# Transformer layer with gated recurrence, top-k sparse attention and gated feed-forward

A Trainium2 kernel in Tile, and a series of changes to it. Each change is traced through the code, then its result is given.

Weights stream from DRAM through `raw` tiles, and Scalar and Vector split each matmul weight into a rounded part and a remainder, so that `mm3` forms a product from three matmuls. Generators in `Side` lanes advance between matmuls and carry norms, transposes and block sums beside the main stream. The feed-forward part runs as a list of `Unit` steps: seven block products per group accumulate in PSUM banks named V, Y and A, `give` stores the results in `d_r`, and the down projection loads them again. Short-lived 2 KiB tiles come from `heap`, which draws on the 38-slot "heap" pool first and on the "stay" pool later. Semaphores follow from the tile accesses, and a tile's slot is free again once all of its accessors are done.

## The inputs

The reference program's inputs, by name, type and shape:

~~~text
x: float32 [1, 512, 2048]
c: float32 [1, 2048]
w_ada: float32 [1, 2048, 12288]
b_ada: float32 [1, 12288]
w_in: float32 [1, 2048, 9040]
lb_logits: float32 [1, 1024]
g_hg: float32 [1, 1024]
w_pa: float32 [1, 1024, 2048]
g_cq: float32 [1, 512]
g_ckv: float32 [1, 256]
w_uq: float32 [1, 512, 4096]
w_iq: float32 [1, 512, 1024]
w_uv: float32 [1, 16, 256, 64]
w_pb: float32 [1, 1024, 2048]
w_out: float32 [1, 2048, 2048]
ln1_g: float32 [1, 2048]
ln1_b: float32 [1, 2048]
w_gate: float32 [1, 2048, 5632]
w_up: float32 [1, 2048, 5632]
w_down: float32 [1, 5632, 2048]
ln2_g: float32 [1, 2048]
ln2_b: float32 [1, 2048]
~~~

## The kernel

This version passes the check below. Parts that the changes do not touch are left out, as marked.

~~~python
import math
from contextlib import ExitStack
import concourse.bass as bass
import concourse.tile as tile
from concourse import mybir
from concourse._compat import with_exitstack
FT = mybir.dt.float32
FR = mybir.dt.float32r
U8 = mybir.dt.uint8
AF = mybir.ActivationFunctionType
OP = mybir.AluOpType
P = 128
D = 2048
T = 512
NT = T // P
KD = D // P
DEPTH = 1
CHUNK = 64
HGH = 8
QR = 512
KVL = 256
SAH = 16
SAV = 64
IDH = 16
IDD = 64
DFF = 5632
NF = DFF // P
NSEL = 128
F_MIN = 1e-6
ALPHA = (2 * DEPTH) ** 0.25
C_CQ, C_KI = 4096, 4864
C_GA, C_GB = 4944, 6992
WA = QR + KVL
NEG = -1e30
TAKEN = -3e38
FAR = 1e33
NRAW = 5
NW = 4
NHEAP = 38
NSTAY = 14
NPRE = 4
NSMALL = 14
PART = 4
NPART = NF // PART
EARLY = {3 + h + 4 * i: ("e", h, 4 * i) for i in range(4) for h in range(4) if h + 4 * i < 13}
EARLY[1] = ("v", 0, 0)
LATE = {h - 1: ("e", h, 12) for h in (1, 2, 3)}
AHEAD = 4
OUT_STAY = (0, 1, 2, 3)
def first_keys():
    ks = [EARLY[k] for k in sorted(EARLY)]
    ks += [("v", 0, i) for i in range(1, 8)] + [("ki", 0, 0), ("ki", 0, 1)]
    for p in range(4):
        ks.append(("iq", p))
        ks += [("g", 0, 2 * p), ("g", 0, 2 * p + 1)]
    for h in range(HGH):
        ks += [("q", h, i) for i in range(2) if h >= 4]
        if h < 4:
            ks += [("vg"[h // 2], 1, 4 * (h % 2) + i) for i in range(4)]
        else:
            ks += [(g, h - 4, i) for g in ("ga", "gb") for i in range(2)]
        ks += [("f", h, i) for i in range(2) if h >= 4]
        if h in LATE:
            ks.append(LATE[h])
    for j in range(4, KD):
        ks += [(g, j, i) for g in ("ga", "gb") for i in range(2)]
    ks += [("uv", 0), ("uv", 1)]
    ks += [("uq", h) for h in range(SAH)]
    ks += [("pa", j) for j in range(AHEAD)]
    for j in range(KD):
        ks += [("pb", j)] + [("pa", j + AHEAD)] * (j + AHEAD < KD)
    stay = [("out", 3, i) for i in OUT_STAY]
    for c in range(4):
        for i in range(8):
            ks += [("out", c, i)] * (("out", c, i) not in ks)
            if c in (1, 2) and i % 4 == 3:
                ks.append(stay.pop(0))
    return ks
def down_keys():
    def down(n):
        return [("down", f, c) for c in range(4) for f in (2 * n, 2 * n + NP2)]
# ... lines 82 to 86 left out
SEVEN = ("p1", "q7", "r6", "p2", "q5", "q4", "p3")
DOWN_SEVEN = ("p1", "q7", "r6", "q5", "p3", "p2", "q4")
NP2 = NF // 2
def block_keys():
    return [(kind, f, i) for f in range(NF) for kind in ("gate", "up") for i in range(2)]
def stream_keys():
    return first_keys() + block_keys() + down_keys()
@with_exitstack
def layer_kernel(ctx, tc, ws, wa, wada, xt, x, cin, bada, lbl, ghg, gcq, gckv, ln1c, lnrow, ident, lvm, dist, out):
    nc = tc.nc
    mmul = nc.tensor.matmul
    cp = ctx.enter_context(tc.tile_pool(name="const", bufs=1))
    wp = ctx.enter_context(tc.tile_pool(name="weights", bufs=NW))
    bp = ctx.enter_context(tc.tile_pool(name="big", bufs=8))
    hp = tc.alloc_tile_pool(name="heap", bufs=NHEAP, side="right")
    pp = ctx.enter_context(tc.tile_pool(name="psum", bufs=8, space=bass.MemoryType.PSUM))
    dp = ctx.enter_context(tc.tile_pool(name="dram", bufs=1, space=bass.MemoryType.DRAM))
    ctx.enter_context(tc.manual_schedule())
    def heap(name, dt=FT, w=T):
        return hp.tile([P, w], dt, name=name, tag="h")
    def passing(name, dt=FT):
        return xp.tile([P, 4, T], dt, name=name, tag="x")
    def big(name, dt=FR):
        return bp.tile([P, 4, T], dt, name=name, tag="big")
    def bank(name):
        return pp.tile([P, T], FT, name=name, tag="ps")
    id_t = cp.tile([P, P], FT, name="id_t")
    one_t = cp.tile([P, P], FT, name="one_t")
    lvm_t = cp.tile([P, 7, 256], U8, name="lvm_t")
    idm_t = cp.tile([P, T], U8, name="idm_t")
    bada_t = cp.tile([P, 96], FT, name="bada_t")
    ada = cp.tile([P, 96], FT, name="ada")
    ada1 = cp.tile([P, 96], FT, name="ada1")
    lb_t = cp.tile([P, DEPTH, HGH], FT, name="lb_t")
    ghg_t = cp.tile([P, HGH], FT, name="ghg_t")
    gcq_t = cp.tile([P, QR // P], FT, name="gcq_t")
    gckv_t = cp.tile([P, KVL // P], FT, name="gckv_t")
    ln1c_t = cp.tile([P, 2, KD], FT, name="ln1c_t")
    eps6 = cp.tile([P, 1], FT, name="eps6")
    eps5 = cp.tile([P, 1], FT, name="eps5")
    idxw = cp.tile([P, NT, IDH], FT, name="idxw")
    lbc = cp.tile([P, HGH], FT, name="lbc")
    lb1 = cp.tile([P, HGH], FT, name="lb1")
    cond = cp.tile([P, D], FT, name="cond", tag="row")
    nc.sync.dma_start(cond[:1], cin)
    nc.scalar.dma_start(bada_t, bada)
    nc.gpsimd.memset(one_t, 1.0)
    nc.gpsimd.memset(eps6, 1e-6)
    nc.gpsimd.memset(eps5, 1e-5)
    spread = [bank(f"cond{i}") for i in range(4)]
    for i in range(4):
        mmul(spread[i], one_t[:1], cond[:1, i * T:(i + 1) * T], start=True, stop=True)
    for i in range(4):
        nc.scalar.activation(cond[:, i * T:(i + 1) * T], spread[i], AF.Silu)
    for n in range(28):
        mmul(spread[n % 4][:, :P], one_t, one_t, start=True, stop=True)
    del spread
    class Side:
        def __init__(self):
            self.lanes = []
            self.count = 0
        def add(self, lane, gen):
            while len(self.lanes) <= lane:
                self.lanes.append([])
            self.lanes[lane].append(gen)
        def step(self):
            for lane in self.lanes:
                while lane:
                    try:
                        next(lane[0])
                        break
                    except StopIteration:
                        lane.pop(0)
        def drain(self, lane):
            while self.lanes[lane]:
                try:
                    next(self.lanes[lane][0])
                except StopIteration:
                    self.lanes[lane].pop(0)
    side = Side()
    def mm(*a, **k):
        mmul(*a, **k)
        side.count += 1
        if side.count % 12 == 0:
            W.split_to(W.due)
            side.step()
    def mm3(ps, ahi, alo, bhi, blo, first, last, f=None, **k):
        f = f or mm
        f(ps, ahi, bhi, start=first, stop=False, **k)
        f(ps, ahi, blo, start=False, stop=False, **k)
        f(ps, alo, bhi, start=False, stop=last, **k)
    def ada_dot(raw, j, n, parts):
        init = bada_t[:, j:j + 1] if n == 0 else ada[:, j:j + 1]
        w = D // parts
        nc.vector.tensor_tensor_reduce(raw, raw, cond[:, n * w:n * w + w], scale=1.0, scalar=init,
                                       op0=OP.mult, op1=OP.add, accum_out=ada[:, j:j + 1])
    keys = first_keys()
    at_row = {k: n for n, k in enumerate(stream_keys())}
    ada_rest = [(j, half) for blk in (2, 4, 3, 5) for j in range(blk * 16, blk * 16 + 16) for half in range(2)]
    first_ada = keys.index(("v", 0, 2))
    entries = []
    for k in range(KD):
        parts = 1 if 0 < k < 12 else 4
        dots = [("a", j, n, parts) for n in range(parts) for j in (16 + k, k)]
        if k:
            entries += dots + [("x", k), ("A", k)]
        else:
            entries += dots[:-2] + [("A", k), ("x", k)] + dots[-2:]
        if k in EARLY:
            entries.append(("w", keys.index(EARLY[k])))
    for i in range(len(EARLY), len(keys)):
        entries.append(("w", i))
        if i >= first_ada and ada_rest:
            entries.append(("a",) + ada_rest.pop(0) + (2,))
            if keys[i][0] in ("ga", "gb") and keys[i][1] >= 6 and ada_rest:
                entries.append(("a",) + ada_rest.pop(0) + (2,))
    assert not ada_rest
    place_of = {e: n for n, e in enumerate(entries)}
    def split(src, hi, lo, engine=nc.vector):
        nc.scalar.activation(hi, src, AF.Copy)
        engine.tensor_sub(lo, src, hi.bitcast(FT))
    class Stream:
# ... lines 209 to 228 left out
        def load_to(self, e):
            while self.ndma < len(self.entries):
                kind = self.entries[self.ndma]
                pool, most = self.room(kind)
                if self.ndma >= e and sum(self.room(self.entries[n])[0] == pool for n in self.raw) >= most:
                    break
                if pool == "big":
                    r = big("rawb", FT).rearrange("p a b -> p (a b)")
                elif pool in ("heap", "xk"):
                    r = heap("raws")
                else:
                    r = wp.tile([P, 1024], FT, name="raw", tag="raw", bufs=NRAW)
                if kind[0] == "w":
                    nc.sync.dma_start(r, ws[at_row[self.keys[kind[1]]]])
                elif kind[0] == "x":
                    nc.sync.dma_start(r, xt[kind[1]])
                elif kind[0] == "A":
                    nc.sync.dma_start(r[:, :WA], wa[kind[1]])
                else:
                    w = D // kind[3]
                    nc.sync.dma_start(r, wada[kind[1]][:, kind[2] * w:kind[2] * w + w])
                self.raw[self.ndma] = r
                self.ndma += 1
        def round_to(self, goal):
            while self.nhi <= min(goal, len(self.entries) - 1):
# ... lines 254 to 260 left out
                else:
                    r = self.raw[e]
                    key = self.keys[kind[1]] if kind[0] == "w" else kind
                    if key[0] in self.scale:
                        self.scale[key[0]](r, key)
                    place = self.held.get(key, self.pair)
                    dst = place()
                    n = WA if kind[0] == "A" else 1024
# ... lines 269 to 272 left out
                    for src, hi, lo in cuts:
                        nc.scalar.activation(hi, src, AF.Copy)
                    self.cuts[e] = cuts
                    self.ready[kind] = dst
                self.nhi += 1
                self.load_to(0)
        def split_to(self, goal):
            self.round_to(goal)
            while self.nlo <= min(goal, len(self.entries) - 1):
                e = self.nlo
                for src, hi, lo in self.cuts.pop(e, ()):
                    nc.vector.tensor_sub(lo, src, hi.bitcast(FT))
                self.raw.pop(e, None)
                self.nlo += 1
                self.load_to(0)
        def pair(self):
            return (wp.tile([P, 1024], FR, name="whi", tag="whi"), wp.tile([P, 1024], FR, name="wlo", tag="wlo"))
        def get(self, *key, ahead=2):
            at = self.place_of["w", self.keys.index(key)]
            goals = [at]
            for e in range(at + 1, len(self.entries)):
                if len(goals) > ahead:
                    break
                if self.entries[e][0] == "w" and self.keys[self.entries[e][1]] not in self.held:
                    goals.append(e)
            if len(goals) <= ahead and not any(e[0] == "w" and self.keys[e[1]] not in self.held for e in self.entries[at + 1:]):
                goals.append(len(self.entries) - 1)
            self.round_to(goals[-1])
            self.split_to(at)
            self.due = goals[-1]
            return self.ready.pop(self.entries[at])
    W = Stream(keys, entries)
    hT_hi, hT_lo = [], []
    def hh(k):
        return hT_hi[k // 4][:, k % 4], hT_lo[k // 4][:, k % 4]
    acc = [bank(f"a{i}") for i in range(6)]
    early = {}
    for dst, src in ((id_t, ident), (lb_t, lbl), (ghg_t, ghg), (gcq_t, gcq), (gckv_t, gckv), (ln1c_t, ln1c)):
        nc.gpsimd.dma_start(dst, src)
    late = []
    def keep(key, ps):
        if key not in early:
            early[key] = heap("early")
            nc.scalar.activation(early[key], ps, AF.Copy)
        else:
            nc.vector.tensor_add(early[key], early[key], ps)
    def keep_late():
        while late:
            keep(*late.pop(0))
    def early_heads(h, k0, ahead):
        whi, wlo = W.get("e", h, k0, ahead=ahead)
        for i, g in enumerate("qf"):
            ps = bank("early")
            for kk in range(4):
                w = slice((i * 4 + kk) * P, (i * 4 + kk) * P + P)
                mm3(ps, whi[:, w], wlo[:, w], *hh(k0 + kk), kk == 0, kk == 3)
            late.append(((g, h), ps))
    lbm = cp.tile([P, HGH], FT, name="lbm")
    lbs = cp.tile([P, HGH], FT, name="lbs")
    lbe = cp.tile([P, DEPTH, HGH], FT, name="lbe")
    def lower_bounds():
        nc.vector.tensor_copy(lbm, lb_t[:, 0])
        for l in range(1, DEPTH):
            nc.vector.tensor_tensor(lbm, lbm, lb_t[:, l], op=OP.max)
        for l in range(DEPTH):
            nc.vector.tensor_sub(lbe[:, l], lb_t[:, l], lbm)
            nc.scalar.activation(lbe[:, l], lbe[:, l], AF.Exp)
        nc.vector.tensor_copy(lbs, lbe[:, 0])
        for l in range(1, DEPTH):
            nc.vector.tensor_add(lbs, lbs, lbe[:, l])
        nc.vector.reciprocal(lbs, lbs)
        for l in range(DEPTH):
            nc.vector.tensor_mul(lbe[:, l], lbe[:, l], lbs)
        nc.vector.tensor_sub(lbc, lbe[:, 0], lbe[:, 0])
        nc.vector.tensor_scalar(lb1, lbc, -1.0, 1.0, op0=OP.mult, op1=OP.add)
    W.split_to(place_of["A", 0])
    W.round_to(place_of["a", 0, 3, 4])
    for k in range(KD):
        if k % 4 == 0:
            hT_hi.append(big(f"hThi{k // 4}"))
            hT_lo.append(big(f"hTlo{k // 4}"))
        if k == 6:
            lvf = [heap(f"lvf{n}", w=448) for n in range(2)]
            for n in range(2):
                nc.sync.dma_start(lvf[n], lvm[n])
        if k == 12:
            lower_bounds()
        if k == 10:
            for w in range(4):
                nc.gpsimd.tensor_copy(lvm_t[:, :, w * 64:w * 64 + 64], lvf[w // 2].rearrange("p (l n) -> p l n", l=7))
                nc.gpsimd.tensor_copy(idm_t[:, w * P:w * P + P], id_t)
            del lvf
        nc.vector.tensor_scalar_add(ada1[:, 16 + k:17 + k], ada[:, 16 + k:17 + k], 1.0)
        W.split_to(place_of["A", k])
        whi, wlo = W.ready.pop(("A", k))
        hk = W.ready.pop(("x", k))
        hi, lo = hh(k)
        nc.scalar.activation(hk, hk, AF.Identity, scale=ada1[:, 16 + k:17 + k], bias=ada[:, k:k + 1])
        nc.scalar.activation(hi, hk, AF.Copy)
        half = (place_of["x", min(k + 1, KD - 1)] + place_of["A", k] + (k in EARLY)) // 2 + (k == 0)
        W.round_to(half)
        nc.vector.tensor_sub(lo, hk, hi.bitcast(FT))
        for n in range(6):
            mm3(acc[n], whi[:, n * P:(n + 1) * P], wlo[:, n * P:(n + 1) * P], hi, lo, k == 0, k == KD - 1)
        if k == KD - 1:
            raws = [heap(f"c{i}") for i in range(6)]
            for i in range(0, 6, 2):
                nc.scalar.activation(raws[i], acc[i], AF.Copy)
                nc.vector.tensor_copy(raws[i + 1], acc[i + 1])
            del acc
        keep_late()
        if k == 1:
            early_v = W.get(*EARLY[k], ahead=0)
        elif k in EARLY:
            early_heads(*EARLY[k][1:], ahead=2 * (k == KD - 1))
        if k in (1, 2):
            for t in (2 * k - 2, 2 * k - 1):
                ps = bank("early")
                for kk in range(2):
                    hi, lo = hh(kk)
                    s, w = slice(t * P, t * P + P), slice(kk * T, kk * T + T)
                    mm3(ps, hi[:, s], lo[:, s], early_v[0][:, w], early_v[1][:, w], kk == 0, kk == 1)
                late.append((("v", t), ps))
        if k + 1 < KD:
            W.round_to(place_of["A", k + 1])
    keep_late()
    d_cq = dp.tile([6, P, T], FT, name="d_cq")
    cq_hi = [heap(f"cqhi{i}", FR) for i in range(4)]
    cq_lo = [heap(f"cqlo{i}", FR) for i in range(4)]
    def rms_side():
        for idx, g, n in (((0, 1, 2, 3), gcq_t, QR), ((4, 5), gckv_t, KVL)):
            sqs = {i: heap("csq") for i in idx}
            for i in idx:
                nc.scalar.activation(sqs[i], raws[i], AF.Square)
            for i in idx[1:]:
                nc.gpsimd.tensor_add(sqs[idx[0]], sqs[idx[0]], sqs[i])
            yield
            yield
            ps = bank("rms")
            mmul(ps, one_t, sqs[idx[0]], start=True, stop=True)
            yield
            rs = heap("rs")
            nc.scalar.activation(rs, ps, AF.Sqrt, scale=1.0 / n, bias=eps6)
            nc.vector.reciprocal(rs, rs)
            yield
            for i in idx:
                nc.vector.scalar_tensor_tensor(raws[i], raws[i], g[:, i - idx[0]:i - idx[0] + 1], rs, op0=OP.mult, op1=OP.mult)
                if n == QR:
                    split(raws[i], cq_hi[i], cq_lo[i])
                nc.gpsimd.dma_start(d_cq[i], raws[i])
                raws[i] = None
                yield
    side.add(0, rms_side())
    isc = {1: heap("isc1", w=256), 2: heap("isc2", w=384), 3: heap("isc3")}
    far = {}
    kx_hi, kx_lo = heap("kxhi", FR), heap("kxlo", FR)
    def key_side(t):
        h = slice(0, IDD)
        split(t[h], kx_hi[h], kx_lo[h])
        for a in (kx_hi, kx_lo):
# ... lines 433 to 437 left out
        for i in range(NT):
            nc.tensor.transpose(ps[:, i * IDH:(i + 1) * IDH], iw[:IDH, i * P:i * P + P], id_t[:IDH, :IDH])
        nc.scalar.activation(idxw, ps[:, :NT * IDH].rearrange("p (t h) -> p t h", h=IDH), AF.Copy,
                             scale=IDH ** -0.5 * IDD ** -0.5)
    def index_queries(ps, h):
        lo = heap("qilo", FR)
        x = [heap("qi", FR) for e in range(2)]
        half = [slice(0, IDD), slice(IDD, P)]
        for e, s in enumerate(half):
            nc.scalar.activation(x[e][s], ps[s], AF.Copy)
        for e, s in enumerate(half):
            nc.vector.tensor_sub(lo[s], ps[s], x[e][s].bitcast(FT))
# ... lines 450 to 459 left out
        def add(i, n, b):
            w = idxw[:, i, head:head + 1]
            r = heap("relu")
            nc.scalar.activation(r[:, :n], b[:, :n], AF.Relu)
            if head == 0:
                nc.vector.tensor_scalar_mul(isc[i][:, :n], r[:, :n], w)
            else:
                nc.vector.scalar_tensor_tensor(isc[i][:, :n], r[:, :n], w, isc[i][:, :n], op0=OP.mult, op1=OP.add)
# ... lines 468 to 474 left out
    m8 = cp.tile([P, 8], FT, name="m8")
    def topk_side():
# ... lines 477 to 499 left out
        isc.clear()
    def wide_part(banks, kind, grp, i, k0=0):
        whi, wlo = W.get(kind, grp, i)
        for kk in range(2):
            k = 2 * i + kk
            hi, lo = hh(k)
            for t in range(NT):
                s = slice(t * P, (t + 1) * P)
                w = slice(kk * T, kk * T + T)
                mm3(banks[t], hi[:, s], lo[:, s], whi[:, w], wlo[:, w], 2 * i + kk == k0, k == KD - 1)
    def wide_out(banks, kind):
        res = []
        def out():
# ... lines 513 to 533 left out
    def plus(res, ps, part):
        if part is None:
            nc.scalar.activation(res, ps, AF.Copy)
        else:
            nc.vector.tensor_add(res, part, ps)
# ... lines 539 to 559 left out
    d_ya = dp.tile([HGH, P, T], FT, name="d_ya")
    def hgrn_side(h, q, F, v, g):
# ... lines 562 to 575 left out
        for lev in range(7):
            m = 1 << lev
            src = 0, 256 + m
            tgt = m, 256 - m
            def seg(t, start, step):
                return bass.AP(tensor=t.tensor, offset=t.offset + start, ap=[list(t.ap[0]), [step, 2], [2 * m, P // m], [1, m]])
            def end(t, start, step):
                return bass.AP(tensor=t.tensor, offset=t.offset + start, ap=[list(t.ap[0]), [step, 2], [2 * m, P // m], [0, m]])
            qv = qs.rearrange("p (two n m) -> p two n m", two=2, m=m)
# ... lines 585 to 615 left out
        S = heap("S")
# ... lines 617 to 647 left out
    d_gate = dp.tile([2, KD, P, T], FT, name="d_gate")
# ... lines 649 to 655 left out
    for h in range(HGH):
# ... lines 657 to 675 left out
        if h < 4:
            F = early.pop(("f", h))
            nc.scalar.activation(F, F, AF.Sigmoid)
        else:
            F = heap("F")
# ... lines 681 to 698 left out
    for j in range(4, KD):
        if j == 12:
# ... lines 701 to 703 left out
            first = cp.tile([P, 8, 2, P], FT, name="first", tag="row")
# ... lines 705 to 824 left out
    def sum_jobs(groups):
        for g in groups:
            for i in range(1, 5):
                d_sum[g, f"S{i}"] = dp.tile([P, 1040], FT, name="sum_%s_%d" % ("_".join(map(str, g)), i))[:, :1024]
# ... lines 829 to 831 left out
    def add_up(g, dst, src, add):
        nc.gpsimd.dma_start(d_sum[g, dst], block(g, src), **({"accum_op": OP.add} if add else {}))
    jobs = sum_jobs([("gu", n) for n in range(NPRE)])
    jobs += sum_jobs([("dn", n, cc) for n in range(NP2 // 2) for cc in range(2)])
    def more(n):
        for _ in range(min(n, len(jobs))):
            add_up(*jobs.pop(0))
# ... lines 839 to 869 left out
    def yb_side():
        for _ in range(7):
            yb_split()
            yield
# ... lines 874 to 883 left out
    d_row = dp.tile([2, KD, P], FT, name="d_row")
# ... lines 885 to 892 left out
    def gate_row(n, name):
        r = cp.tile([P, D], FT, name=name, tag="row")
        nc.gpsimd.dma_start(r, d_row[n].rearrange("k p -> (k p)").rearrange("(o d) -> o d", o=1).to_broadcast([P, D]))
        return r
    gtm = gate_row(0, "gtm")
    colA = cp.tile([P, KD], FT, name="colA")
    colB = cp.tile([P, KD], FT, name="colB")
# ... lines 900 to 903 left out
    def scaled(gate):
        def f(r, key):
            c = key[1] if key[0] == "out" else key[2]
            g = gate[:, c * T:c * T + T].rearrange("p (o n) -> p o n", o=1).to_broadcast([P, 2, T])
            rv = r.rearrange("p (o n) -> p o n", o=2)
            nc.vector.tensor_mul(rv, rv, g)
        return f
    W.scale["out"] = scaled(gtm)
    def hold_out():
        w = passing("wo", FR)
        return [(w[:, 0], w[:, 1]), (w[:, 2], w[:, 3])]
# ... lines 915 to 932 left out
    hp = ctx.enter_context(tc.tile_pool(name="stay", bufs=NSTAY, side="right", reuse_waits="tile"))
    xp = tc.alloc_tile_pool(name="pass", bufs=6, side="right", reuse_waits="tile")
    st1 = [cp.tile([P, 24], FT, name=f"st{t}", tag=f"st{t}") for t in range(NT)]
    d_z = dp.tile([NT, 4, P, T], FT, name="d_z")
    d_r = {(i, n): dp.tile([P, 2, 2 * P], FT, name=f"d_{i}_{n}") for i in SEVEN for n in range(NP2 // 2)}
    mv1, zt, hraw, second = {}, {}, {}, []
    def ln_scale(st, name):
        mv = cp.tile([P, 8], FT, name=name, tag=name, bufs=4)
# ... lines 941 to 945 left out
    def xin_load(xi, t, c):
        nc.gpsimd.dma_start(xi, x[t * P:t * P + P, c * T:c * T + T])
    def first_raws():
        row = cp.tile([P, D], FT, name="h2row", tag="row")
        return [row[:, c * T:c * T + T] for c in range(4)]
    def finish1(t):
        mv1[t] = mv = ln_scale(st1[t], "mv1")
        s = slice(t * P, t * P + P)
        z = zt.pop(t)
        for c in (2, 3, 0, 1):
            if t == NT - 1 and c < 2:
                nc.scalar.activation(z[:, c], z[:, c], AF.Identity, scale=mv[:, 3:4], bias=mv[:, 4:5])
            else:
                nc.vector.tensor_scalar(z[:, c], z[:, c], mv[:, 0:1], mv[:, 3:4], op0=OP.subtract, op1=OP.mult)
        raws = first_raws() if t == 0 else None
        if t == NT - 1:
            second.append(passing("h22"))
        for _ in range(1 if t < NT - 1 else 3):
            yield
        for pair in (2, 0):
            bs = []
            for c in (pair, pair + 1):
                ps = bank("zt")
                for k in range(4):
                    nc.tensor.transpose(ps[:, k * P:k * P + P], z[:, c, k * P:k * P + P], id_t)
                bs.append((c, ps))
            for c, ps in bs:
                h2 = hraw[t, c] = raws[c] if raws else second[0][:, c - 2] if second and c >= 2 else heap("h2")
                for k in range(4):
                    n = 4 * c + k
                    a, b = h2[:, k * P:k * P + P], ps[:, k * P:k * P + P]
                    nc.scalar.activation(a, b, AF.Identity, scale=colA[:, n:n + 1], bias=colB[:, n:n + 1])
                if t < 2 or c >= 2:
                    v = h2.rearrange("p (k q) -> p k q", k=4)
                    nc.vector.tensor_copy(m_hi[c][:, :, s], v)
                    nc.vector.tensor_sub(m_lo[c][:, :, s], v, m_hi[c][:, :, s].bitcast(FT))
            yield
    sums = {}
    def put(v, hi, lo):
        v = v.rearrange("p (k q) -> p k q", k=4)
        nc.scalar.activation(hi, v, AF.Copy)
        nc.vector.tensor_sub(lo, v, hi.bitcast(FT))
    def block_sums():
        for i in ("R7", "R6", "R5", "R4"):
            raw = {}
            for t in (0, 1):
                for c in range(2):
                    h11, h12, h21, h22 = (hraw.get(at) for at in ((t, c), (t + 2, c), (t, c + 2), (t + 2, c + 2)))
                    if i == "R7":
                        raw[t, c] = h22
                        nc.vector.tensor_sub(h22, h12, h22)
                    elif i == "R6":
                        raw[t, c] = h22
                        nc.vector.tensor_sub(h22, h22, h11)
                    elif i == "R5":
                        raw[t, c] = h12
                        nc.vector.tensor_sub(h12, h11, h12)
                        del hraw[t, c], hraw[t + 2, c]
                    else:
                        raw[t, c] = h21
                        nc.vector.tensor_add(h21, h21, h22)
                        del hraw[t, c + 2], hraw[t + 2, c + 2]
                    del h11, h12, h21, h22
            if i == "R4":
                second.clear()
            if i != "R5":
                sums[i] = [passing(f"{i}_{c}", FR) for c in range(2)]
            for t, c in list(raw):
                s = slice(t * P, t * P + P)
                s2 = slice(t * P + 2 * P, t * P + 3 * P)
                if i == "R5":
                    put(raw.pop((t, c)), m_hi[c][:, :, s2], m_lo[c][:, :, s2])
                else:
                    put(raw.pop((t, c)), sums[i][c][:, :, s], sums[i][c][:, :, s2])
                yield
    def mh(k):
        return m_hi[k // 4][:, k % 4], m_lo[k // 4][:, k % 4]
    def piece(w, n):
        if isinstance(w, list):
            return w[n]
        return w[0][:, n * T:n * T + T], w[1][:, n * T:n * T + T]
    def out_mm(ps, t, i, w, first, last):
        for kk in range(2):
            hi, lo = mh(2 * i + kk)
            s = slice(t * P, t * P + P)
            mm3(ps, hi[:, s], lo[:, s], *piece(w, kk), first and kk == 0, last and kk == 1)
    class Unit:
        def __init__(self, group, i, at=0):
            self.group, self.i, self.at = group, i, at
            self.pair = None
    first = [("gu", n) for n in range(NPRE)]
    steps = [Unit(first[n], i) for n0 in range(0, NPRE, 2) for i in ("p1", "p2") for n in (n0, n0 + 1)]
    steps += [Unit(g, i) for i in ("q7", "r6") for g in first]
    steps += [Unit(g, i) for g in first for i in ("q5", "q4", "p3")]
    for n in range(NPRE, 2 * NP2):
        steps += [Unit(("gu", n), i) for i in SEVEN]
    nsteps = len(steps)
    steps += [Unit(("dn", n, cc), i) for i in DOWN_SEVEN for n in range(NP2 // 2) for cc in range(2)]
    raws = {}
    fetch, adds = {}, {}
    for n in range(NPRE, 2 * NP2):
        s = NPRE * 7 + (n - NPRE) * 7
        for ahead, what in ((8, "11"), (8, "21"), (6, "22"), (4, "12")):
            fetch.setdefault(s - ahead, []).append((("gu", n), what))
        for ahead, what in ((3, "S3"), (3, "S1"), (2, "S2"), (-2, "S4")):
            adds.setdefault(s - ahead, []).append((("gu", n), what))
    for n, u in enumerate(steps):
        if u.group[0] == "dn" or u.group in first:
            fetch.setdefault(max(n - 6, -1 if n < 5 else 0), []).append((u.group, u.i))
    OF = {"p1": "11", "q7": "S3", "r6": "S2", "p2": "12", "q5": "S1", "q4": "22", "p3": "S4"}
    def new_raw():
        return wp.tile([P, 1024], FT, name="raw", tag="raw", bufs=NRAW)
    def fetch_behind(step):
        for group, what in fetch.pop(step, ()):
            if what == "12":
                row = cp.tile([P, D], FT, name="wrow", tag="row")
# ... lines 1062 to 1065 left out
            nc.sync.dma_start(r, block(group, OF.get(what, what)))
    def add_behind(step):
        add = nc.vector.tensor_add
        for g, what in adds.pop(step, ()):
            if what == "S3":
                add(raws[g, "S3"], raws[g, "21"], raws[g, "11"])
            elif what == "S1":
                r = raws[g, "S1"] = raws.pop((g, "21"))
                add(r, r, raws[g, "22"])
            elif what == "S2":
                r = raws[g, "S2"] = raws.pop((g, "11"))
                add(r, r, raws[g, "S1"])
            else:
                r = raws[g, "S4"] = raws.pop((g, "kept"))
                add(r, r, raws.pop((g, "12")))
    def prepare(step):
        if step >= len(steps):
            return
        u = steps[step]
        g = u.group
        r = raws.pop((g, u.i), None)
        if r is None:
            r = raws[g, OF[u.i]]
            if u.i == "r6":
                raws[g, "kept"] = r
            if u.i not in ("p1", "p2"):
                del raws[g, OF[u.i]]
        u.pair = u.place() if hasattr(u, "place") else W.pair()
        if isinstance(u.pair, list):
            for k, (hi, lo) in enumerate(u.pair):
                split(r[:, k * T:k * T + T], hi, lo)
        else:
            split(r, *u.pair)
    for c in range(4):
        if c < 3:
            xs = passing("x")
            for t in range(NT):
                xin_load(xs[:, t], t, c)
            banks = [bank(f"y{t}") for t in range(NT)]
            for i in range(8):
                w = W.get("out", c, i)
                more(1)
                for t in range(NT):
                    out_mm(banks[t], t, i, w, i == 0, i == 7)
        else:
            wl = {i: W.get("out", c, i, ahead=min(2, 7 - i)) for i in range(4)}
        for t in range(NT):
            if c == 3:
# ... lines 1114 to 1120 left out
                if t == NT - 1:
                    fetch_behind(-1)
                for n, i in enumerate(order):
                    if i not in wl:
                        wl[i] = W.get("out", c, i, ahead=min(2, 7 - i))
                    out_mm(ps, t, i, wl[i], n == 0, n == 7)
                    if t == NT - 1 and n in (3, 4, 5):
                        del wl[n + 1]
                        prepare(n - 3)
            else:
                ps, z = banks[t], xs[:, t]
            nc.vector.scalar_tensor_tensor(z, z, ALPHA, ps, op0=OP.mult, op1=OP.add)
            nc.vector.bn_stats(st1[t][:, c * 6:c * 6 + 6], z)
            nc.gpsimd.dma_start(d_z[t, c], z)
            if c == 3:
                side.add(t, finish1(t))
    side.add(NT - 1, block_sums())
    del banks, xs, wl, w, ps, z, gtm
    W.scale.clear()
    def factor(i, k):
        if i[0] == "p":
            c, cols = k // 4 + 2 * (i != "p1"), slice(0, 2 * P) if i != "p3" else slice(2 * P, T)
        elif i == "q5":
            c, cols = k // 4, slice(2 * P, T)
        else:
            s = sums["R" + i[1]][k // 4][:, k % 4]
            return s[:, :2 * P], s[:, 2 * P:]
        return m_hi[c][:, k % 4, cols], m_lo[c][:, k % 4, cols]
    H = 2 * P
    acc, tmp, act, acc_copy = {}, {}, {}, []
    pace = cp.tile([P, 1], FT, name="pace")
    CHAIN = {"p1": "V", "r6": "V", "q5": "V", "p3": "V", "q7": "Y", "q4": "Y", "p2": "A"}
    FRESH = ("p1", "q7", "p2")
    DONE = ("p3", "q4", "p2")
    def gu_product(u):
        n = u.group[1]
        i, name = u.i, CHAIN[u.i]
        if i in FRESH:
            acc[n, name] = bank(name)
        ps = acc[n, name][:, :H]
        whi, wlo = u.pair
        for k in range(8):
            w = slice(k * P, k * P + P)
            mm3(ps, whi[:, w], wlo[:, w], *factor(i, k), i in FRESH and k == 0, k == 7, f=mmul, skip_group_check=True)
            if n < NPRE and k % 4 == 3:
                side.step()
    def gu_use(u):
        n, i = u.group[1], u.i
        p, up = n // 2, n % 2
        ps = acc[n, CHAIN[i]][:, :H]
        t = tmp.setdefault(n, {})
        if i == "p1":
            t["e"] = heap("e")
            nc.scalar.activation(t["e"][:, :H], ps, AF.Copy)
        elif i == "q7":
            t["yv"] = heap("yv")
            nc.scalar.activation(t["yv"][:, :H], ps, AF.Copy)
            acc_copy[:] = [t["yv"][:, :1]]
        elif i == "r6":
            nc.scalar.activation(t["yv"][:, H:], ps, AF.Copy)
        elif i == "p2":
            e = t.pop("e")[:, :H]
            if up:
                nc.vector.tensor_add(e, e, ps)
                nc.vector.tensor_mul(act[p][:, :H], act[p][:, :H], e)
            else:
                a = act[p] = heap("act")
                nc.vector.tensor_add(a[:, :H], e, ps)
                nc.scalar.activation(a[:, :H], a[:, :H], AF.Silu)
        elif i == "q5":
            vq = heap("vq")[:, :H]
            t["c"] = heap("c") if up else heap("act")
            nc.scalar.activation(vq, ps, AF.Copy)
            acc_copy[:] = [vq[:, :1]]
            nc.vector.tensor_sub(t["c"][:, H:], t["yv"][:, :H], vq)
        elif i == "q4":
            c = t.pop("c")
            nc.vector.tensor_sub(c[:, :H], ps, t.pop("yv")[:, H:])
            if up:
                nc.vector.tensor_mul(act[p + NP2], act[p + NP2], c)
            else:
                act[p + NP2] = c
                nc.scalar.activation(c, c, AF.Silu)
        elif up:
            a, b = act.pop(p), act.pop(p + NP2)
            nc.vector.tensor_mul(a[:, H:], a[:, H:], ps)
            give(p, a, b)
        else:
            nc.scalar.activation(act[p][:, H:], ps, AF.Silu)
        if i in DONE:
            del acc[n, CHAIN[i]]
    def give(p, a, b):
        r, q = heap("r"), heap("r")
        sub = nc.vector.tensor_sub
        sub(r[:, :H], a[:, :H], a[:, H:])
        sub(r[:, H:], a[:, H:], b[:, H:])
        sub(q[:, :H], r[:, H:], a[:, :H])
        nc.vector.tensor_add(q[:, H:], b[:, :H], q[:, :H])
        for i, v in (("p1", a[:, :H]), ("q7", r[:, H:]), ("r6", q[:, :H]), ("p2", b[:, :H]), ("q5", r[:, :H]),
                     ("q4", q[:, H:]), ("p3", b[:, H:])):
            nc.gpsimd.dma_start(d_r[i, p // 2][:, p % 2], v)
    facts = {}
    part = {}
    small = heap
    def factor_load(i, n):
        r = facts[i, n] = heap("raws")
        nc.sync.dma_start(r, d_r[i, n].rearrange("p k q -> p (k q)"))
    def factor_tiles(i, n):
        r = facts[i, n]
        facts[i, n] = (small("fhi", FR), small("flo", FR))
        split(r, *facts[i, n])
    def dn_mm(u, t):
        (_, n, cc), i = u.group, u.i
        hi, lo = facts[i, n]
        at = CHAIN[i], cc, t
        fresh = n == 0 and i in FRESH + ("q4",)
        if fresh:
            acc[at] = bank(f"dn{CHAIN[i]}")
        for k in range(2):
            s = slice(k * H + t * P, k * H + t * P + P)
            mm3(acc[at], hi[:, s], lo[:, s], *piece(u.pair, k), fresh and k == 0,
                n == NP2 // 2 - 1 and k == 1, f=mmul, skip_group_check=True)
    def dn_product(u):
        for t in range(2):
            dn_mm(u, t)
            side.step()
    def dn_use(u):
        (_, n, cc), i = u.group, u.i
        if cc == 1:
            del facts[i, n]
        if n < NP2 // 2 - 1:
            return
        for t in range(2):
            ps = acc[CHAIN[i], cc, t]
            j = 2 * cc + t
            if i == "p1":
                nc.scalar.activation(part["E"][:, j], ps, AF.Copy)
            elif i == "q7":
                nc.scalar.activation(part["Y"][:, j], ps, AF.Copy)
# ... lines 1260 to 1307 left out
    st2 = [cp.tile([P, 24], FT, name=f"sf{t}", tag=f"st{t}") for t in range(NT)]
# ... lines 1309 to 1355 left out
    KEEP = 8
    def keep_big():
        w = big("wkeep")
        return [(w[:, k], w[:, 2 + k]) for k in range(2)]
    def keep_small():
        return [(small("wkhi", FR), small("wklo", FR)) for k in range(2)]
    for n, u in enumerate(steps[len(steps) - KEEP:]):
        u.place = keep_small if n < 2 else keep_big
    for step in range(len(steps)):
        u = steps[step]
        if step + 3 < len(steps):
            prepare(step + 3)
        fetch_behind(step)
        for ahead, do in ((4, factor_tiles), (8, factor_load)):
            if step + ahead < len(steps):
                v = steps[step + ahead]
                if v.group[0] == "dn" and v.group[2] == 0:
                    do(v.i, v.group[1])
        last = step >= len(steps) - KEEP
        if u.group[0] == "gu":
            gu_product(u)
            gu_use(u)
        elif not last:
            dn_product(u)
            dn_use(u)
        add_behind(step)
        if not last:
            u.pair = None
        if step == 3 * NPRE + 2:
            for t in range(NT):
                side.drain(t)
            assert not hraw
        if u.group[0] == "gu" and u.group[1] >= NPRE and u.i in ("q7", "q5"):
            nc.gpsimd.tensor_copy(pace, acc_copy[0])
            more(1)
        if step == nsteps - 1:
            del m_hi, m_lo
            mh = None
            sums.clear()
            xp.release()
            yp = ctx.enter_context(tc.tile_pool(name="tail", bufs=24, side="right", reuse_waits="tile"))
            small = lambda name, dt=FT: yp.tile([P, T], dt, name=name, tag="y")
            for i in "EYVR":
                part[i] = big(i, FT)
            side.add(0, base_side())
            side.add(1, end_side())
    side.drain(0)
    side.drain(1)
    assert not jobs and not ends
    for t in range(2):
        for cc in range(2):
            for u in steps[len(steps) - KEEP:]:
                if u.group[2] == cc:
                    dn_mm(u, t)
            y, v = acc.pop(("Y", cc, t)), part["V"][:, 2 * cc + t]
            nc.vector.tensor_mul(y, y, gtf[0][:, (cc + 2) * T:(cc + 3) * T])
            nc.vector.tensor_add(y, y, v)
# ... lines 1413 to 1417 left out
        z = ys[0]
        nc.scalar.activation(z, z, AF.Identity, scale=mv[:, 3:4], bias=mv[:, 4:5])
        for c in (1, 2, 3):
            y = bank("n1") if c == 1 else ys[c]
# ... lines 1422 to 1432 left out
def token_order():
    import numpy as np
    pos = np.arange(T).reshape(NT, P)
    pos[2:] = pos[2:, ::-1].copy()
    return pos.reshape(-1)
# ... lines 1438 to 1479 left out
    def cols(v):
        return np.ascontiguousarray(v.reshape(-1, P).T)
# ... lines 1482 to 1510 left out
def kernel(**inputs):
# ... lines 1512 to 1516 left out
    args = [nc.dram_tensor(k, list(v.shape), mybir.dt.from_np(v.dtype), kind="ExternalInput").ap() for k, v in arrays.items()]
    args.append(nc.dram_tensor("out_0_dram", [T, D], FT, kind="ExternalOutput").ap())
# ... lines 1519 to 1523 left out
~~~

## The check

Each version is built for the chip and then run in the instruction-level simulator with its race detector on. The run must end, and the outputs must be finite and agree with the reference within bounds. A version can fail by a data race (a PSUM bank conflict among them), a semaphore race, a deadlock, NaN or inf, wrong values, a read of memory that it has not written, or a refusal by the build. The simulator fills memory that was never written with NaN and refuses most reads of bytes that still belong to an earlier tile. Tile gives a tile its slot at its first write; tiles of one tag take their slots in the order in which the code first writes them, while other ready work may be reordered; a deadlock over slots is found when the kernel is built.

## Change 1, to the kernel above

~~~diff
--- before.py
+++ after.py
@@ -327,8 +327,7 @@
                 w = slice((i * 4 + kk) * P, (i * 4 + kk) * P + P)
                 mm3(ps, whi[:, w], wlo[:, w], *hh(k0 + kk), kk == 0, kk == 3)
             late.append(((g, h), ps))
-    lbm = cp.tile([P, HGH], FT, name="lbm")
-    lbs = cp.tile([P, HGH], FT, name="lbs")
+    lbm, lbs = lbc, lb1
     lbe = cp.tile([P, DEPTH, HGH], FT, name="lbe")
     def lower_bounds():
         nc.vector.tensor_copy(lbm, lb_t[:, 0])
@@ -355,8 +354,6 @@
             lvf = [heap(f"lvf{n}", w=448) for n in range(2)]
             for n in range(2):
                 nc.sync.dma_start(lvf[n], lvm[n])
-        if k == 12:
-            lower_bounds()
         if k == 10:
             for w in range(4):
                 nc.gpsimd.tensor_copy(lvm_t[:, :, w * 64:w * 64 + 64], lvf[w // 2].rearrange("p (l n) -> p l n", l=7))
@@ -374,17 +371,17 @@
         nc.vector.tensor_sub(lo, hk, hi.bitcast(FT))
         for n in range(6):
             mm3(acc[n], whi[:, n * P:(n + 1) * P], wlo[:, n * P:(n + 1) * P], hi, lo, k == 0, k == KD - 1)
+        keep_late()
+        if k == 1:
+            early_v = W.get(*EARLY[k], ahead=0)
+        elif k in EARLY:
+            early_heads(*EARLY[k][1:], ahead=2 * (k == KD - 1))
         if k == KD - 1:
             raws = [heap(f"c{i}") for i in range(6)]
             for i in range(0, 6, 2):
                 nc.scalar.activation(raws[i], acc[i], AF.Copy)
                 nc.vector.tensor_copy(raws[i + 1], acc[i + 1])
             del acc
-        keep_late()
-        if k == 1:
-            early_v = W.get(*EARLY[k], ahead=0)
-        elif k in EARLY:
-            early_heads(*EARLY[k][1:], ahead=2 * (k == KD - 1))
         if k in (1, 2):
             for t in (2 * k - 2, 2 * k - 1):
                 ps = bank("early")
@@ -423,6 +420,11 @@
                 raws[i] = None
                 yield
     side.add(0, rms_side())
+    def bounds_side():
+        for _ in range(12):
+            yield
+        lower_bounds()
+    side.add(1, bounds_side())
     isc = {1: heap("isc1", w=256), 2: heap("isc2", w=384), 3: heap("isc3")}
     far = {}
     kx_hi, kx_lo = heap("kxhi", FR), heap("kxlo", FR)
@@ -1034,9 +1036,9 @@
             self.group, self.i, self.at = group, i, at
             self.pair = None
     first = [("gu", n) for n in range(NPRE)]
-    steps = [Unit(first[n], i) for n0 in range(0, NPRE, 2) for i in ("p1", "p2") for n in (n0, n0 + 1)]
+    steps = [Unit(first[n], i) for n0 in range(0, NPRE, 2) for i in ("p1", "p2", "p3") for n in (n0, n0 + 1)]
     steps += [Unit(g, i) for i in ("q7", "r6") for g in first]
-    steps += [Unit(g, i) for g in first for i in ("q5", "q4", "p3")]
+    steps += [Unit(g, i) for g in first for i in ("q5", "q4")]
     for n in range(NPRE, 2 * NP2):
         steps += [Unit(("gu", n), i) for i in SEVEN]
     nsteps = len(steps)
@@ -1154,21 +1156,27 @@
     DONE = ("p3", "q4", "p2")
     def gu_product(u):
         n = u.group[1]
-        i, name = u.i, CHAIN[u.i]
-        if i in FRESH:
+        i, name, fresh = u.i, CHAIN[u.i], u.i in FRESH
+        if i == "p3" and n < NPRE:
+            name, fresh = "B", True
+        if fresh:
             acc[n, name] = bank(name)
         ps = acc[n, name][:, :H]
         whi, wlo = u.pair
         for k in range(8):
             w = slice(k * P, k * P + P)
-            mm3(ps, whi[:, w], wlo[:, w], *factor(i, k), i in FRESH and k == 0, k == 7, f=mmul, skip_group_check=True)
-            if n < NPRE and k % 4 == 3:
+            mm3(ps, whi[:, w], wlo[:, w], *factor(i, k), fresh and k == 0, k == 7, f=mmul, skip_group_check=True)
+            if n < NPRE and (k == 7 or k == 3 and i in ("p1", "p2") and n < 2):
                 side.step()
     def gu_use(u):
         n, i = u.group[1], u.i
         p, up = n // 2, n % 2
+        t = tmp.setdefault(n, {})
+        if i == "p3" and n < NPRE:
+            t["b"] = t.pop("e2") if up else act[p][:, H:]
+            nc.scalar.activation(t["b"], acc.pop((n, "B"))[:, :H], AF.Copy)
+            return
         ps = acc[n, CHAIN[i]][:, :H]
-        t = tmp.setdefault(n, {})
         if i == "p1":
             t["e"] = heap("e")
             nc.scalar.activation(t["e"][:, :H], ps, AF.Copy)
@@ -1179,6 +1187,8 @@
         elif i == "r6":
             nc.scalar.activation(t["yv"][:, H:], ps, AF.Copy)
         elif i == "p2":
+            if n < NPRE:
+                t["e2"] = t["e"][:, H:]
             e = t.pop("e")[:, :H]
             if up:
                 nc.vector.tensor_add(e, e, ps)
@@ -1193,6 +1203,9 @@
             nc.scalar.activation(vq, ps, AF.Copy)
             acc_copy[:] = [vq[:, :1]]
             nc.vector.tensor_sub(t["c"][:, H:], t["yv"][:, :H], vq)
+            if n < NPRE:
+                nc.vector.tensor_add(t["b"], t["b"], vq)
+                del acc[n, "V"]
         elif i == "q4":
             c = t.pop("c")
             nc.vector.tensor_sub(c[:, :H], ps, t.pop("yv")[:, H:])
@@ -1201,14 +1214,19 @@
             else:
                 act[p + NP2] = c
                 nc.scalar.activation(c, c, AF.Silu)
-        elif up:
+            if n < NPRE:
+                last_block(p, up, t.pop("b"))
+        else:
+            last_block(p, up, ps)
+        if i in DONE:
+            del acc[n, CHAIN[i]]
+    def last_block(p, up, c12):
+        if up:
             a, b = act.pop(p), act.pop(p + NP2)
-            nc.vector.tensor_mul(a[:, H:], a[:, H:], ps)
+            nc.vector.tensor_mul(a[:, H:], a[:, H:], c12)
             give(p, a, b)
         else:
-            nc.scalar.activation(act[p][:, H:], ps, AF.Silu)
-        if i in DONE:
-            del acc[n, CHAIN[i]]
+            nc.scalar.activation(act[p][:, H:], c12, AF.Silu)
     def give(p, a, b):
         r, q = heap("r"), heap("r")
         sub = nc.vector.tensor_sub
@@ -1381,7 +1399,7 @@
         add_behind(step)
         if not last:
             u.pair = None
-        if step == 3 * NPRE + 2:
+        if step == 4 * NPRE + 2:
             for t in range(NT):
                 side.drain(t)
             assert not hraw
~~~

For the first NPRE groups the change computes p3 early into bank "B", parks it in unused halves of `e` or `act` tiles, and adds q5 later; side steps, the drain and `lower_bounds` also move. Two things are to be checked: whether the 14 "stay" slots suffice in first-write order, and whether `finish1` writes the `m_hi` and `m_lo` columns that p3 reads before p3 runs.

`finish1` first writes ten `heap("h2")` tiles: four each for t = 1 and t = 2, two for t = 3. `block_sums` frees the first of them at R5. Lane 3 spends calls 1 to 5 in `finish1(3)`, 6 to 9 on R7 and 10 to 13 on R6; call 14 opens R5. The new condition steps the lanes twice in steps 0 to 3 and once afterwards, so 4·2 + 5 = 13 calls precede the use in step 8, p2 of group 2.

There `nc.vector.tensor_add(a[:, :H], e, ps)` first writes `act[1]`. Ten h2, `act[0]`, and the `e` of groups 1, 2 and 3 hold all 14 slots. Group 2's `e` is an operand of this add. Group 3's is read in step 9; `act[0]` and group 1's `e`, which carries `b`, are needed until step 23. The R5 subtractions come in step 9 behind the add, and `tc.manual_schedule()` keeps Vector's instructions in the order written.

The p3 columns of t = 3 are written on call 4, in step 1, ahead of step 4. The add still waits for a slot that only later work frees.

Verdict: it deadlocks.

Result: the version deadlocked.

~~~text
DeadlockException: Deadlock detected!
Tile act_12432 (needed by I-12433, InstTensorTensor from kernel.py::1198) is waiting for a slot of tag 'h' of pool 'stay' (bufs=14); all of that tag's slots are held by act_12215, e_12154, e_12362, e_12397, h2_11850, h2_11857, h2_11886, h2_11893, h2_11974, h2_11981, h2_12018, h2_12023, h2_12185, h2_12190.
Tile raw_12512 (needed by I-12513, InstDMACopy from kernel.py::1068) is waiting for a slot of tag 'raw' (without tag= or offset=, a tile's tag is its name) of pool 'weights' (bufs=5); all of that tag's slots are held by raw_12333, raw_12368, raw_12403, raw_12439, raw_12478.
If the tiles on a line above must be live at the same time, raise bufs= for their tag or give some of them another tag.
  line 1537, in kernel: with tile.TileContext(nc) as tc:
~~~

## Change 2, to the kernel above

This one passes the check and is taken as given; some later changes start from it.

~~~diff
--- before.py
+++ after.py
@@ -37,7 +37,7 @@
 NRAW = 5
 NW = 4
 NHEAP = 38
-NSTAY = 14
+NSTAY = 15
 NPRE = 4
 NSMALL = 14
 PART = 4
@@ -327,8 +327,7 @@
                 w = slice((i * 4 + kk) * P, (i * 4 + kk) * P + P)
                 mm3(ps, whi[:, w], wlo[:, w], *hh(k0 + kk), kk == 0, kk == 3)
             late.append(((g, h), ps))
-    lbm = cp.tile([P, HGH], FT, name="lbm")
-    lbs = cp.tile([P, HGH], FT, name="lbs")
+    lbm, lbs = lbc, lb1
     lbe = cp.tile([P, DEPTH, HGH], FT, name="lbe")
     def lower_bounds():
         nc.vector.tensor_copy(lbm, lb_t[:, 0])
@@ -355,8 +354,6 @@
             lvf = [heap(f"lvf{n}", w=448) for n in range(2)]
             for n in range(2):
                 nc.sync.dma_start(lvf[n], lvm[n])
-        if k == 12:
-            lower_bounds()
         if k == 10:
             for w in range(4):
                 nc.gpsimd.tensor_copy(lvm_t[:, :, w * 64:w * 64 + 64], lvf[w // 2].rearrange("p (l n) -> p l n", l=7))
@@ -374,17 +371,17 @@
         nc.vector.tensor_sub(lo, hk, hi.bitcast(FT))
         for n in range(6):
             mm3(acc[n], whi[:, n * P:(n + 1) * P], wlo[:, n * P:(n + 1) * P], hi, lo, k == 0, k == KD - 1)
+        keep_late()
+        if k == 1:
+            early_v = W.get(*EARLY[k], ahead=0)
+        elif k in EARLY:
+            early_heads(*EARLY[k][1:], ahead=2 * (k == KD - 1))
         if k == KD - 1:
             raws = [heap(f"c{i}") for i in range(6)]
             for i in range(0, 6, 2):
                 nc.scalar.activation(raws[i], acc[i], AF.Copy)
                 nc.vector.tensor_copy(raws[i + 1], acc[i + 1])
             del acc
-        keep_late()
-        if k == 1:
-            early_v = W.get(*EARLY[k], ahead=0)
-        elif k in EARLY:
-            early_heads(*EARLY[k][1:], ahead=2 * (k == KD - 1))
         if k in (1, 2):
             for t in (2 * k - 2, 2 * k - 1):
                 ps = bank("early")
@@ -423,6 +420,11 @@
                 raws[i] = None
                 yield
     side.add(0, rms_side())
+    def bounds_side():
+        for _ in range(12):
+            yield
+        lower_bounds()
+    side.add(1, bounds_side())
     isc = {1: heap("isc1", w=256), 2: heap("isc2", w=384), 3: heap("isc3")}
     far = {}
     kx_hi, kx_lo = heap("kxhi", FR), heap("kxlo", FR)
@@ -1034,9 +1036,9 @@
             self.group, self.i, self.at = group, i, at
             self.pair = None
     first = [("gu", n) for n in range(NPRE)]
-    steps = [Unit(first[n], i) for n0 in range(0, NPRE, 2) for i in ("p1", "p2") for n in (n0, n0 + 1)]
+    steps = [Unit(first[n], i) for n0 in range(0, NPRE, 2) for i in ("p1", "p2", "p3") for n in (n0, n0 + 1)]
     steps += [Unit(g, i) for i in ("q7", "r6") for g in first]
-    steps += [Unit(g, i) for g in first for i in ("q5", "q4", "p3")]
+    steps += [Unit(g, i) for g in first for i in ("q5", "q4")]
     for n in range(NPRE, 2 * NP2):
         steps += [Unit(("gu", n), i) for i in SEVEN]
     nsteps = len(steps)
@@ -1154,21 +1156,27 @@
     DONE = ("p3", "q4", "p2")
     def gu_product(u):
         n = u.group[1]
-        i, name = u.i, CHAIN[u.i]
-        if i in FRESH:
+        i, name, fresh = u.i, CHAIN[u.i], u.i in FRESH
+        if i == "p3" and n < NPRE:
+            name, fresh = "B", True
+        if fresh:
             acc[n, name] = bank(name)
         ps = acc[n, name][:, :H]
         whi, wlo = u.pair
         for k in range(8):
             w = slice(k * P, k * P + P)
-            mm3(ps, whi[:, w], wlo[:, w], *factor(i, k), i in FRESH and k == 0, k == 7, f=mmul, skip_group_check=True)
-            if n < NPRE and k % 4 == 3:
+            mm3(ps, whi[:, w], wlo[:, w], *factor(i, k), fresh and k == 0, k == 7, f=mmul, skip_group_check=True)
+            if n < NPRE and (k == 7 or k == 3 and i in ("p1", "p2") and n < 2):
                 side.step()
     def gu_use(u):
         n, i = u.group[1], u.i
         p, up = n // 2, n % 2
+        t = tmp.setdefault(n, {})
+        if i == "p3" and n < NPRE:
+            t["b"] = t.pop("e2") if up else act[p][:, H:]
+            nc.scalar.activation(t["b"], acc.pop((n, "B"))[:, :H], AF.Copy)
+            return
         ps = acc[n, CHAIN[i]][:, :H]
-        t = tmp.setdefault(n, {})
         if i == "p1":
             t["e"] = heap("e")
             nc.scalar.activation(t["e"][:, :H], ps, AF.Copy)
@@ -1179,6 +1187,8 @@
         elif i == "r6":
             nc.scalar.activation(t["yv"][:, H:], ps, AF.Copy)
         elif i == "p2":
+            if n < NPRE:
+                t["e2"] = t["e"][:, H:]
             e = t.pop("e")[:, :H]
             if up:
                 nc.vector.tensor_add(e, e, ps)
@@ -1193,6 +1203,9 @@
             nc.scalar.activation(vq, ps, AF.Copy)
             acc_copy[:] = [vq[:, :1]]
             nc.vector.tensor_sub(t["c"][:, H:], t["yv"][:, :H], vq)
+            if n < NPRE:
+                nc.vector.tensor_add(t["b"], t["b"], vq)
+                del acc[n, "V"]
         elif i == "q4":
             c = t.pop("c")
             nc.vector.tensor_sub(c[:, :H], ps, t.pop("yv")[:, H:])
@@ -1201,14 +1214,19 @@
             else:
                 act[p + NP2] = c
                 nc.scalar.activation(c, c, AF.Silu)
-        elif up:
+            if n < NPRE:
+                last_block(p, up, t.pop("b"))
+        else:
+            last_block(p, up, ps)
+        if i in DONE:
+            del acc[n, CHAIN[i]]
+    def last_block(p, up, c12):
+        if up:
             a, b = act.pop(p), act.pop(p + NP2)
-            nc.vector.tensor_mul(a[:, H:], a[:, H:], ps)
+            nc.vector.tensor_mul(a[:, H:], a[:, H:], c12)
             give(p, a, b)
         else:
-            nc.scalar.activation(act[p][:, H:], ps, AF.Silu)
-        if i in DONE:
-            del acc[n, CHAIN[i]]
+            nc.scalar.activation(act[p][:, H:], c12, AF.Silu)
     def give(p, a, b):
         r, q = heap("r"), heap("r")
         sub = nc.vector.tensor_sub
@@ -1381,7 +1399,7 @@
         add_behind(step)
         if not last:
             u.pair = None
-        if step == 3 * NPRE + 2:
+        if step == 4 * NPRE + 2:
             for t in range(NT):
                 side.drain(t)
             assert not hraw
~~~

## Change 3, on top of change 2

This one passes the check and is taken as given; a later change starts from it.

~~~diff
--- before.py
+++ after.py
@@ -96,8 +96,9 @@
     nc = tc.nc
     mmul = nc.tensor.matmul
     cp = ctx.enter_context(tc.tile_pool(name="const", bufs=1))
-    wp = ctx.enter_context(tc.tile_pool(name="weights", bufs=NW))
+    wp = ctx.enter_context(tc.tile_pool(name="raw", bufs=NRAW))
     bp = ctx.enter_context(tc.tile_pool(name="big", bufs=8))
+    wq = [tc.alloc_tile_pool(name="weights", bufs=NW)]
     hp = tc.alloc_tile_pool(name="heap", bufs=NHEAP, side="right")
     pp = ctx.enter_context(tc.tile_pool(name="psum", bufs=8, space=bass.MemoryType.PSUM))
     dp = ctx.enter_context(tc.tile_pool(name="dram", bufs=1, space=bass.MemoryType.DRAM))
@@ -114,7 +115,6 @@
     one_t = cp.tile([P, P], FT, name="one_t")
     lvm_t = cp.tile([P, 7, 256], U8, name="lvm_t")
     idm_t = cp.tile([P, T], U8, name="idm_t")
-    bada_t = cp.tile([P, 96], FT, name="bada_t")
     ada = cp.tile([P, 96], FT, name="ada")
     ada1 = cp.tile([P, 96], FT, name="ada1")
     lb_t = cp.tile([P, DEPTH, HGH], FT, name="lb_t")
@@ -129,7 +129,7 @@
     lb1 = cp.tile([P, HGH], FT, name="lb1")
     cond = cp.tile([P, D], FT, name="cond", tag="row")
     nc.sync.dma_start(cond[:1], cin)
-    nc.scalar.dma_start(bada_t, bada)
+    nc.scalar.dma_start(ada, bada)
     nc.gpsimd.memset(one_t, 1.0)
     nc.gpsimd.memset(eps6, 1e-6)
     nc.gpsimd.memset(eps5, 1e-5)
@@ -176,9 +176,8 @@
         f(ps, ahi, blo, start=False, stop=False, **k)
         f(ps, alo, bhi, start=False, stop=last, **k)
     def ada_dot(raw, j, n, parts):
-        init = bada_t[:, j:j + 1] if n == 0 else ada[:, j:j + 1]
         w = D // parts
-        nc.vector.tensor_tensor_reduce(raw, raw, cond[:, n * w:n * w + w], scale=1.0, scalar=init,
+        nc.vector.tensor_tensor_reduce(raw, raw, cond[:, n * w:n * w + w], scale=1.0, scalar=ada[:, j:j + 1],
                                        op0=OP.mult, op1=OP.add, accum_out=ada[:, j:j + 1])
     keys = first_keys()
     at_row = {k: n for n, k in enumerate(stream_keys())}
@@ -286,7 +285,7 @@
                 self.nlo += 1
                 self.load_to(0)
         def pair(self):
-            return (wp.tile([P, 1024], FR, name="whi", tag="whi"), wp.tile([P, 1024], FR, name="wlo", tag="wlo"))
+            return tuple(wq[0].tile([P, 1024], FR, name=n, tag=n) for n in ("whi", "wlo"))
         def get(self, *key, ahead=2):
             at = self.place_of["w", self.keys.index(key)]
             goals = [at]
@@ -1126,8 +1125,15 @@
                     if i not in wl:
                         wl[i] = W.get("out", c, i, ahead=min(2, 7 - i))
                     out_mm(ps, t, i, wl[i], n == 0, n == 7)
+                    if t == NT - 1 and n == 3:
+                        for k in range(4, 8):
+                            del wl[k]
+                        del w
+                        wq[0].release()
+                        shift = ctx.enter_context(tc.tile_pool(name="shift", bufs=1))
+                        shift.tile([P, 16], FT, name="shift")
+                        wq[0] = ctx.enter_context(tc.tile_pool(name="weights2", bufs=NW, reuse_waits="tile"))
                     if t == NT - 1 and n in (3, 4, 5):
-                        del wl[n + 1]
                         prepare(n - 3)
             else:
                 ps, z = banks[t], xs[:, t]
@@ -1137,7 +1143,7 @@
             if c == 3:
                 side.add(t, finish1(t))
     side.add(NT - 1, block_sums())
-    del banks, xs, wl, w, ps, z, gtm
+    del banks, xs, wl, ps, z, gtm
     W.scale.clear()
     def factor(i, k):
         if i[0] == "p":
@@ -1411,6 +1417,8 @@
             mh = None
             sums.clear()
             xp.release()
+            shift2 = ctx.enter_context(tc.tile_pool(name="shift2", bufs=1, side="right"))
+            shift2.tile([P, 16], FT, name="shift2")
             yp = ctx.enter_context(tc.tile_pool(name="tail", bufs=24, side="right", reuse_waits="tile"))
             small = lambda name, dt=FT: yp.tile([P, T], dt, name=name, tag="y")
             for i in "EYVR":
~~~

## Change 4, on top of change 2

~~~diff
--- before.py
+++ after.py
@@ -37,7 +37,7 @@
 NRAW = 5
 NW = 4
 NHEAP = 38
-NSTAY = 15
+NSTAY = 14
 NPRE = 4
 NSMALL = 14
 PART = 4
@@ -327,7 +327,8 @@
                 w = slice((i * 4 + kk) * P, (i * 4 + kk) * P + P)
                 mm3(ps, whi[:, w], wlo[:, w], *hh(k0 + kk), kk == 0, kk == 3)
             late.append(((g, h), ps))
-    lbm, lbs = lbc, lb1
+    lbm = cp.tile([P, HGH], FT, name="lbm")
+    lbs = cp.tile([P, HGH], FT, name="lbs")
     lbe = cp.tile([P, DEPTH, HGH], FT, name="lbe")
     def lower_bounds():
         nc.vector.tensor_copy(lbm, lb_t[:, 0])
@@ -1166,14 +1167,14 @@
         for k in range(8):
             w = slice(k * P, k * P + P)
             mm3(ps, whi[:, w], wlo[:, w], *factor(i, k), fresh and k == 0, k == 7, f=mmul, skip_group_check=True)
-            if n < NPRE and (k == 7 or k == 3 and i in ("p1", "p2") and n < 2):
+            if n < NPRE and k % 4 == 3:
                 side.step()
     def gu_use(u):
         n, i = u.group[1], u.i
         p, up = n // 2, n % 2
         t = tmp.setdefault(n, {})
         if i == "p3" and n < NPRE:
-            t["b"] = t.pop("e2") if up else act[p][:, H:]
+            t["b"] = heap("b")[:, :H]
             nc.scalar.activation(t["b"], acc.pop((n, "B"))[:, :H], AF.Copy)
             return
         ps = acc[n, CHAIN[i]][:, :H]
@@ -1187,8 +1188,6 @@
         elif i == "r6":
             nc.scalar.activation(t["yv"][:, H:], ps, AF.Copy)
         elif i == "p2":
-            if n < NPRE:
-                t["e2"] = t["e"][:, H:]
             e = t.pop("e")[:, :H]
             if up:
                 nc.vector.tensor_add(e, e, ps)
@@ -1399,7 +1398,7 @@
         add_behind(step)
         if not last:
             u.pair = None
-        if step == 4 * NPRE + 2:
+        if step == 5 * NPRE + 1:
             for t in range(NT):
                 side.drain(t)
             assert not hraw
~~~

The change sets NSTAY back to 14, gives the early p3 result its own `heap("b")` tile, restores `lbm` and `lbs`, steps the side generators twice per product, and drains at step 5 * NPRE + 1. Two things are to be checked: whether 14 "stay" slots hold the four `b` tiles beside the other live tiles, and whether `block_sums` writes each factor before its product reads it.

`heap` tiles are first written as follows. Eight h2, for t = 1 and t = 2, exist before step 0; `e` of groups 0 and 1 makes ten. Step 2 adds two h2 and `act[0]`, 13, and p2 then frees group 0's `e`; step 3 frees group 1's. That leaves 11, and the `b` tiles of steps 4 and 5 make 13. In step 6 `e` of group 2 is at most the 14th. With `k % 4 == 3` each product makes two calls, so call 14 falls inside step 6's product: the R5 subtractions end the use of two h2, and each following put ends another. They stand ahead of step 7's `e`. `act[1]` comes in step 8, after R5's last put on call 17. The remaining `b` tiles come in steps 10 and 11, when R4 is ending. Then two `act`, four `b` and four `yv` make ten, and `vq` and `c` make twelve.

`block_sums` starts on call 6 and takes four calls per factor. R7 is written by step 4, R6 by step 6, R5 by step 8 and R4 by step 10. The readers come later: q7 from step 12, r6 from 16, q5 from 20, q4 from 21. R5 overwrites columns from 2P of `m_hi[0]` and `m_hi[1]`, while p1 reads those below 2P and p3 reads `m_hi[2]` and `m_hi[3]`. The drain in step 21 finds empty lanes.

Verdict: it passes the check.

Result: the version passed the check.

## Change 5, on top of change 3

~~~diff
--- before.py
+++ after.py
@@ -37,7 +37,7 @@
 NRAW = 5
 NW = 4
 NHEAP = 38
-NSTAY = 15
+NSTAY = 14
 NPRE = 4
 NSMALL = 14
 PART = 4
@@ -115,6 +115,7 @@
     one_t = cp.tile([P, P], FT, name="one_t")
     lvm_t = cp.tile([P, 7, 256], U8, name="lvm_t")
     idm_t = cp.tile([P, T], U8, name="idm_t")
+    bada_t = cp.tile([P, 96], FT, name="bada_t")
     ada = cp.tile([P, 96], FT, name="ada")
     ada1 = cp.tile([P, 96], FT, name="ada1")
     lb_t = cp.tile([P, DEPTH, HGH], FT, name="lb_t")
@@ -129,7 +130,7 @@
     lb1 = cp.tile([P, HGH], FT, name="lb1")
     cond = cp.tile([P, D], FT, name="cond", tag="row")
     nc.sync.dma_start(cond[:1], cin)
-    nc.scalar.dma_start(ada, bada)
+    nc.scalar.dma_start(bada_t, bada)
     nc.gpsimd.memset(one_t, 1.0)
     nc.gpsimd.memset(eps6, 1e-6)
     nc.gpsimd.memset(eps5, 1e-5)
@@ -176,8 +177,9 @@
         f(ps, ahi, blo, start=False, stop=False, **k)
         f(ps, alo, bhi, start=False, stop=last, **k)
     def ada_dot(raw, j, n, parts):
+        init = bada_t[:, j:j + 1] if n == 0 else ada[:, j:j + 1]
         w = D // parts
-        nc.vector.tensor_tensor_reduce(raw, raw, cond[:, n * w:n * w + w], scale=1.0, scalar=ada[:, j:j + 1],
+        nc.vector.tensor_tensor_reduce(raw, raw, cond[:, n * w:n * w + w], scale=1.0, scalar=init,
                                        op0=OP.mult, op1=OP.add, accum_out=ada[:, j:j + 1])
     keys = first_keys()
     at_row = {k: n for n, k in enumerate(stream_keys())}
~~~

The change sets NSTAY back to 14 and restores the separate `bada_t` tile as the starting value of each `ada_dot` sum. Two things are to be checked: whether 14 "stay" slots suffice for the `hraw`, `e`, `yv` and `act` tiles in first-write order, and whether SBUF holds `bada_t` together with the "shift", "weights2", "shift2" and "tail" pools.

Step 8 is p2 of group 2, whose `nc.vector.tensor_add(a[:, :H], e, ps)` first writes `act[1]`. Before it ten h2 tiles have been written: four each for t = 1 and 2, two for t = 3. `act[0]` and group 1's `e`, whose upper half carries `b`, serve until q4 in step 23. The `e` of groups 2 and 3 come from steps 6 and 7. This makes 14, and `NSTAY` is now 14.

An h2 slot returns first at R5. Lane 3 spends five calls in `finish1(3)`, four on R7 and four on R6; the products up to step 8 make 4·2 + 5 = 13 calls. R5 therefore begins in step 9, with Vector subtractions queued behind the add, and `tc.manual_schedule()` keeps Vector's instructions in the order written. Group 2's `e` is an operand of the waiting add, and group 3's is read in step 9.

`bada_t` takes 384 bytes per partition, while the dropped slot gives back 2,048, so the pools need less than in the version it starts from. Space suffices; the add, the subtractions and the slots wait on each other.

Verdict: it deadlocks.

Result: the version deadlocked.

~~~text
DeadlockException: Deadlock detected!
Tile act_12443 (needed by I-12444, InstTensorTensor from kernel.py::1206) is waiting for a slot of tag 'h' of pool 'stay' (bufs=14); all of that tag's slots are held by act_12226, e_12165, e_12373, e_12408, h2_11853, h2_11860, h2_11889, h2_11896, h2_11977, h2_11984, h2_12029, h2_12034, h2_12196, h2_12201.
Tile raw_12523 (needed by I-12524, InstDMACopy from kernel.py::1069) is waiting for a slot of tag 'raw' (without tag= or offset=, a tile's tag is its name) of pool 'raw' (bufs=5); all of that tag's slots are held by raw_12344, raw_12379, raw_12414, raw_12450, raw_12489.
If the tiles on a line above must be live at the same time, raise bufs= for their tag or give some of them another tag.
  line 1547, in kernel: with tile.TileContext(nc) as tc:
~~~
